# A change to a kernel

A Trainium2 kernel in Tile. Each change is traced through the code before it is run; then its result is given, and at the end why.

## The inputs

From the reference program:

~~~python
D_MODEL = 1024
BATCH = 1
SEQ = 512
DEPTH = 2
N_EVEN = (DEPTH + 1) // 2
N_ODD = DEPTH // 2
SB_HEADS = 8
SB_HEAD_DIM = 64
SB_WIDTH = SB_HEADS * SB_HEAD_DIM
QUERY_BLOCK = 128
POOL_WINDOWS = (2, 4, 8, 16)
POOL_WIDTH = D_MODEL - SB_WIDTH
POOL_GROUP = POOL_WIDTH // len(POOL_WINDOWS)
AB_IN_WIDTH = 3 * SB_WIDTH + POOL_WIDTH
SSM_WIDTH = D_MODEL
SSM_GROUP = 16
SSM_GROUPS = SSM_WIDTH // SSM_GROUP
SSM_STATE = 64
DT_MIN = 1e-3
DT_MAX = 1e-1
MEM_LEN = 256
XA_HEADS = 4
XA_HEAD_DIM = D_MODEL // XA_HEADS
D_FF = 2816
CONV_WIDTH = 3
EPS = 1e-6
kernel_name = "hybrid_stickbreak_pool_s5_block"
~~~

The reference program's inputs, by name, type and shape:

~~~text
x: float32 [1, 512, 1024]
mem: float32 [1, 256, 1024]
norm_mix: float32 [2, 1024]
norm_xattn: float32 [2, 1024]
norm_ffn: float32 [2, 1024]
norm_mem: float32 [1024]
norm_final: float32 [1024]
ab_w_in: float32 [1, 1024, 2048]
pool_w: float32 [1, 4, 128, 128]
pool_scale: float32 [1, 512]
ab_w_out: float32 [1, 1024, 1024]
ssm_w_in: float32 [1, 1024, 1024]
ssm_lam_re: float32 [1, 64, 64]
ssm_lam_im: float32 [1, 64, 64]
ssm_log_dt: float32 [1, 64]
ssm_b_re: float32 [1, 64, 64, 16]
ssm_b_im: float32 [1, 64, 64, 16]
ssm_c_re: float32 [1, 64, 16, 64]
ssm_c_im: float32 [1, 64, 16, 64]
ssm_d: float32 [1, 1024]
ssm_w_glu: float32 [1, 1024, 2048]
xa_w_q: float32 [2, 1024, 1024]
xa_w_kv: float32 [2, 1024, 2048]
xa_w_o: float32 [2, 1024, 1024]
ffn_w_up: float32 [2, 1024, 5632]
ffn_conv_w: float32 [2, 3, 5632]
ffn_conv_b: float32 [2, 5632]
ffn_w_down: float32 [2, 2816, 1024]
~~~

## The kernel

This version passes the check below. Parts that the changes do not touch are left out, as marked.

~~~python
import math
from contextlib import ExitStack, contextmanager
import concourse.bass as bass
import concourse.tile as tile
from concourse import mybir
from concourse._compat import with_exitstack
F32 = mybir.dt.float32
F32R = mybir.dt.float32r
I32 = mybir.dt.int32
BF16 = mybir.dt.bfloat16
AF = mybir.ActivationFunctionType
ALU = mybir.AluOpType
# ... lines 13 to 15 left out
KD = D // 128
# ... lines 17 to 19 left out
MEM = 256
# ... lines 21 to 53 left out
):
    nc = tc.nc
    V, A, G, T = nc.vector, nc.scalar, nc.gpsimd, nc.tensor
# ... lines 57 to 59 left out
    wp = ctx.enter_context(tc.tile_pool(name="wp", bufs=4))
    tp = ctx.enter_context(tc.tile_pool(name="tp", bufs=32))
# ... lines 62 to 70 left out
                pools[k] = st.enter_context(tc.tile_pool(name="ps" + k, bufs=v, space=PSUM, reuse_waits="tile"))
# ... lines 72 to 75 left out
        return pools["A"].tile([128, 512], F32, tag="ps", name=name)
# ... lines 77 to 87 left out
        return tp.tile([128, 512], dt, tag="t", name=name)
    def region(name):
        return tc.tile_pool(name=name, bufs=1, reuse_waits="tile")
    def copy_hi(o, i):
        A.activation(out=o, in_=i, func=AF.Copy)
    def sub_lo(o, i, hi):
        V.tensor_tensor(out=o, in0=i, in1=hi.bitcast(F32), op=ALU.subtract)
# ... lines 95 to 97 left out
        raw = wp.tile([128, 512], F32, tag="wr", name="wr")
# ... lines 99 to 135 left out
                raw = wp.tile([128, 512], F32, tag="wr", name="wr")
# ... lines 137 to 161 left out
    def sproj(ps, acts, n=512, first=True, last=True):
        k, nk = 0, len(acts)
        while k < nk:
            hi, lo = W.take()
            for q in range(hi.shape[1]):
                mm3(ps, hi[:, q, :], lo[:, q, :], acts[k][0][:, :n], acts[k][1][:, :n],
# ... lines 168 to 170 left out
        T.matmul(ps, lhsT=lh, rhs=rh, start=first, stop=False)
        T.matmul(ps, lhsT=lh, rhs=rl, start=False, stop=False)
        T.matmul(ps, lhsT=ll, rhs=rh, start=False, stop=last)
    def proj(ps, w, acts, n=512):
        for k in range(len(acts)):
            mm3(ps, w[k][0], w[k][1], acts[k][0][:, :n], acts[k][1][:, :n],
                k == 0, k == len(acts) - 1)
# ... lines 178 to 190 left out
    def gcol(idx, layer, m):
        c = goff[idx] + layer * KD + m
        return gcols[:, c:c + 1]
# ... lines 194 to 203 left out
        V.tensor_scalar(out=i[:, :n], in0=v.bitcast(I32), scalar1=1, scalar2=None, op0=ALU.logical_shift_right)
        V.tensor_scalar(out=y.bitcast(I32)[:, :n], in0=i[:, :n], scalar1=-1, scalar2=0x5F3759DF,
                        op0=ALU.mult, op1=ALU.add)
# ... lines 207 to 213 left out
        V.tensor_scalar(out=v[:, :n], in0=ss, scalar1=1.0 / D, scalar2=EPS, op0=ALU.mult, op1=ALU.add)
# ... lines 215 to 219 left out
        V.tensor_tensor(out=dg[:, :n, :], in0=ident.unsqueeze(1).to_broadcast([128, n, 128]),
                        in1=rc[:, :n].unsqueeze(2).to_broadcast([128, n, 128]), op=ALU.mult)
        return dg
    def norm_row(rc, n, perm=False, dst=None, dg=None):
# ... lines 224 to 229 left out
        if perm:
            A.activation(out=dst.rearrange("p (j k) -> p j k", j=8),
                         in_=pr.rearrange("p (k j) -> p j k", j=8), func=AF.Copy)
        else:
            A.activation(out=dst[:, :n * 128], in_=pr[:, :n * 128], func=AF.Copy)
        return dst
    class Norm:
        def __init__(self, idx, layer, perm=False, conv=True, stats=True):
            self.idx, self.layer, self.perm, self.conv, self.stats = idx, layer, perm, conv, stats
            self.acts = []
            if stats:
                self.acc = np_.tile([128, 512], F32, tag="acc", bufs=1, name="acc")
        def tile(self, m, ps=None):
            if self.conv:
                g = gcol(self.idx, self.layer, m)
# ... lines 245 to 251 left out
                A.activation(out=ho, in_=src, func=AF.Copy, scale=g)
                V.scalar_tensor_tensor(out=lo, in0=src, scalar=g, in1=ho.bitcast(F32), op0=ALU.mult, op1=ALU.subtract)
                self.acts.append((h, l))
# ... lines 255 to 271 left out
        V.tensor_tensor(out=xT[m], in0=xT[m], in1=ps, op=ALU.add)
# ... lines 273 to 280 left out
    def ssm_params(wide):
# ... lines 282 to 368 left out
        tt(cs1, cs1, t1, ALU.subtract)
        V.reciprocal(out=den, in_=den)
# ... lines 371 to 374 left out
        def cmul(outr, outi, ar, ai, br, bi, n=1):
# ... lines 376 to 380 left out
            gtt(outr, outr, t, ALU.subtract)
# ... lines 382 to 398 left out
        for (dst, x1, x2, op) in ((gr, nre, li[:, 0, :], ALU.add), (gi, li[:, 0, :], nre, ALU.subtract)):
# ... lines 400 to 410 left out
        gtt(gr[:, 1:8, :], gr[:, 1:8, :], t, ALU.subtract)
# ... lines 412 to 424 left out
        for n, (src, s0, s1, rev) in enumerate(((gr, 1.0, 1.0, True), (gi, -1.0, 1.0, True),
# ... lines 426 to 433 left out
            A.activation(out=w[0:64], in_=ps[0:64], func=AF.Copy, scale=s0)
            A.activation(out=w[64:128], in_=ps[0:64], func=AF.Copy, scale=s1)
            nc.scalar.dma_start(out=d_pw[n], in_=w)
        yield
        ps = psC("psmu")
# ... lines 439 to 441 left out
        for half in range(2):
            o = slice(half * 64, half * 64 + 64)
            A.activation(out=mu8[o], in_=ps[0:64, 0:64], func=AF.Copy)
            A.activation(out=ph8[o, 0], in_=ps[0:64, 64:128], func=AF.Copy)
            A.activation(out=ph8[o, 1], in_=ps[0:64, 128:192], func=AF.Copy, scale=1.0 - 2.0 * half)
    def ssm_tables(rg):
        for b in range(NB):
# ... lines 449 to 454 left out
            while n < 63:
# ... lines 456 to 463 left out
                G.tensor_tensor(out=dst[0], in0=dst[0], in1=tq[:, :, :c], op=ALU.subtract)
# ... lines 465 to 485 left out
    def ssm_prep_ops(rg, at):
        pB, pBi = (rg.tile([128, 8, 64], F32, tag=f"pw{q}", name="pB") for q in range(2))
        pC, pCi = (rg.tile([128, 9, 64], F32, tag=f"pw{2 + q}", name="pC") for q in range(2))
        def raw_load(src, order, c_major):
# ... lines 490 to 494 left out
            def turn(c0):
# ... lines 496 to 500 left out
                at(1, lambda: A.activation(out=o1, in_=ps, func=AF.Copy))
                at(1, lambda: A.activation(out=o2[0:64], in_=ps[64:128], func=AF.Copy))
                at(1, lambda: A.activation(out=o2[64:128], in_=ps[0:64], func=AF.Copy))
# ... lines 504 to 523 left out
        ps = psC("psds")
        tr(ps[0:16, 0:64], dsk, 64)
        at(1, lambda: A.activation(out=dcol, in_=ps[0:16, 0:64], func=AF.Copy))
# ... lines 527 to 535 left out
        for b in range(2 * NB):
# ... lines 537 to 554 left out
            def keep(gs=gs, big=big, st=st):
                A.activation(out=bz[:, gs, :], in_=big[:, :, :, 7], func=AF.Copy)
                st["w"] = rg.tile([128, 512], F32, tag="ev", bufs=2, name="wi")
                A.activation(out=st["w"], in_=st["ps"], func=AF.Copy)
# ... lines 559 to 565 left out
        for b in range(2 * NB):
# ... lines 567 to 572 left out
                return t[:, 0:9, gs].rearrange("p m g -> p g m").unsqueeze(3).to_broadcast(sh)
            V.tensor_tensor(out=big, in0=vb(c1), in1=vp(pC), op=ALU.mult)
            yield
            V.tensor_tensor(out=bt, in0=vb(c2), in1=vp(pCi), op=ALU.mult)
            yield
            V.tensor_tensor(out=big, in0=big, in1=bt, op=ALU.add)
            st = {}
            def d_part(d, b):
                return d[b // 2][:, (b % 2) * 512:(b % 2) * 512 + 512]
            def evw(name):
                return rg.tile([128, 4, 16, 8], F32, tag="ev", bufs=2, name=name)
            def wout(big=big, st=st):
                st["wo"] = evw("wo")
                A.activation(out=st["wo"], in_=big[:, :, 1:9, :].rearrange("p g j c -> p g c j"), func=AF.Copy)
            def put_wout(b=b, st=st):
                nc.gpsimd.dma_start(out=d_part(d_wout, b), in_=st["wo"].rearrange("p a b c -> p (a b c)"))
            def taps(b=b, big=big, st=st):
                st["ps"] = psC("psk")
                for q in range(4):
                    T.matmul(st["ps"][0:16, q * 128:(q + 1) * 128], lhsT=bz[:, b * 4 + q, :],
                             rhs=big[:, q, 0:8, :], start=True, stop=True)
            def keep(st=st):
                st["kt"] = rg.tile([16, 4, 8, 16], F32, tag="kt", bufs=1, name="kt")
                A.activation(out=st["kt"].rearrange("p a b c -> p (a b c)"), in_=st["ps"][0:16, :], func=AF.Copy)
            def spread(b=b, gs=gs, st=st):
                kt = st["kt"]
                dd = rg.tile([16, 4, 16], F32, tag="dd", bufs=2, name="dd")
                G.tensor_tensor(out=dd, in0=ident[0:16, 0:16].unsqueeze(1).to_broadcast([16, 4, 16]),
                                in1=dcol[:, gs].unsqueeze(2).to_broadcast([16, 4, 16]), op=ALU.mult)
                G.tensor_tensor(out=kt[:, :, 0, :], in0=kt[:, :, 0, :], in1=dd, op=ALU.add)
                ktf = kt.rearrange("p g t c -> p g (t c)")
                for j in range(8):
                    nc.gpsimd.dma_start(out=tzs[b % 2][j:128:8, :, j * 16:128], in_=ktf[:, :, 0:128 - j * 16])
            def band(b=b, st=st):
                st["wt"] = evw("wtt")
                A.activation(out=st["wt"], in_=tzs[b % 2].rearrange("p g (j c) -> p g c j", j=8), func=AF.Copy)
            def put_band(b=b, st=st):
                nc.gpsimd.dma_start(out=d_part(d_t, b), in_=st["wt"].rearrange("p a b c -> p (a b c)"))
            for n, f in ((2, wout), (3, taps), (3, put_wout), (4, keep), (4, spread), (9, band), (10, put_band)):
                at(n, f)
            yield
    class KV:
        @staticmethod
        def weights(layer, kinds=(0, 0)):
            w = xa_w_kv[layer]
            keys = [(w[k * 512:(k + 1) * 512, m * 128:(m + 1) * 128].rearrange("(k p) c -> p k c", p=128), kinds[k])
                    for m in range(KD) for k in range(2)]
            vals = [(w[k * 128:(k + 1) * 128, c:c + 512].unsqueeze(1), k % 2) for c in (D, D + 512) for k in range(KD)]
            return keys + vals
        def __init__(self, pool):
            self.pool = pool
        def load(self):
            self.mr = []
            for i in range(2):
                r = self.pool.tile([128, 1024], F32, tag=f"vl{i}", name="mrow")
                nc.scalar.dma_start(out=r, in_=mem[0, i * 128:(i + 1) * 128, :])
                self.mr.append(r)
        def square(self, q):
            if q == 0:
                self.ss = np_.tile([128, 4], F32, tag="ssm", bufs=1, name="ssm")
            i, c = q // 2, q % 2
            A.activation(out=ttile("mj", F32), in_=self.mr[i][:, c * 512:(c + 1) * 512], func=AF.Square,
                         accum_out=self.ss[:, 2 * c + i:2 * c + i + 1])
        def stats(self):
            ss = self.ss
            V.tensor_tensor(out=ss[:, 0:2], in0=ss[:, 0:2], in1=ss[:, 2:4], op=ALU.add)
            rc = norm_cols(ss[:, 0:2], 2)
            V.tensor_copy(rm[:, 0:2], rc[:, 0:2])
            self.dg = norm_diag(rc, 2, ttile("dgm", F32))
        def row(self):
            norm_row(None, 2, dst=rmb, dg=self.dg)
        def acts(self, m0=0, m1=KD):
            if m0 == 0:
                self.ma = []
            for m in range(m0, m1, 2):
                ps = psC("psm")
                for q in range(2):
                    for i in range(2):
                        tr(ps[:, q * MEM + i * 128:q * MEM + (i + 1) * 128],
                           self.mr[i][:, (m + q) * 128:(m + q + 1) * 128])
                for q in range(2):
                    t = ttile("mem")
                    h, l = t[:, 0:MEM], t[:, MEM:2 * MEM]
                    g, p = gcol(3, 0, m + q), ps[:, q * MEM:(q + 1) * MEM]
                    A.activation(out=h, in_=p, func=AF.Copy, scale=g)
                    V.scalar_tensor_tensor(out=l, in0=p, scalar=g, in1=h.bitcast(F32), op0=ALU.mult, op1=ALU.subtract)
                    self.ma.append((h, l))
            if m1 < KD:
                return
            self.kh = self.pool.tile([128, KD, MEM], F32R, tag="kh", name="kh")
            self.kl = self.pool.tile([128, KD, MEM], F32R, tag="kl", name="kl")
        def k(self, m2):
            ps = psB("psk")
            for i in range(2):
                sproj(ps[:, i * MEM:(i + 1) * MEM], self.ma, MEM)
            f = np_.tile([128, 512], F32, tag="ev", bufs=2, name="kf")
            V.tensor_tensor(out=f.rearrange("p (a b) -> p a b", a=2), in0=ps.rearrange("p (a b) -> p a b", a=2),
                            in1=rmb.unsqueeze(1).to_broadcast([128, 2, MEM]), op=ALU.mult)
            hv = self.kh[:, 2 * m2:2 * m2 + 2, :].rearrange("p a b -> p (a b)")
            lv = self.kl[:, 2 * m2:2 * m2 + 2, :].rearrange("p a b -> p (a b)")
            copy_hi(hv, f)
            sub_lo(lv, f, hv)
        def v_steps(self, half, n=8):
            cs_ = slice(half * 512, half * 512 + 512)
            st = {}
            def step(k0):
                if k0 == 0:
                    st[0] = [psB("psv") for _ in range(2)]
                pv = st[0]
                for k in range(k0, k0 + n):
                    wh, wl = W.take()
                    mh, ml = self.ma[k]
                    for i in range(2):
                        sl = slice(i * 128, (i + 1) * 128)
                        mm3(pv[i], mh[:, sl], ml[:, sl], wh[:, 0, :], wl[:, 0, :], k == 0, k == KD - 1)
                if k0 + n == KD:
                    if half == 0:
                        self.vh = [self.pool.tile([128, D], F32R, tag=f"vh{i}", name="vh") for i in range(2)]
                        self.vl = [self.pool.tile([128, D], F32R, tag=f"vl{i}", name="vl") for i in range(2)]
                    for i in range(2):
                        A.activation(out=self.vh[i][:, cs_], in_=pv[i], func=AF.Copy, scale=rm[:, i:i + 1])
                        V.scalar_tensor_tensor(out=self.vl[i][:, cs_], in0=pv[i], scalar=rm[:, i:i + 1],
                                               in1=self.vh[i][:, cs_].bitcast(F32), op0=ALU.mult, op1=ALU.subtract)
            return [lambda k0=k0: step(k0) for k0 in range(0, KD, n)]
        def v(self, half):
            for f in self.v_steps(half):
                f()
        def all(self):
            return self.kh, self.kl, self.vh, self.vl
    NG1 = 3
    def glu_col(i):
        return (i + 1) % 2 * KD + i // 2
    def ssm_weights():
        kw = KV.weights(1)
        for b in range(NB):
            W.cols(ssm_w_in[0], b)
            if b >= 4:
                W.todo += kw[4 * (b - 4):4 * (b - 3)]
        W.todo += kw[16:]
        for i in range(NG1):
            W.cols(ssm_w_glu[0], glu_col(i), 0, 6)
        for i in range(NG1):
            W.cols(ssm_w_glu[0], glu_col(i), 6, 2)
        for i in range(NG1, 2 * KD):
            W.cols(ssm_w_glu[0], glu_col(i))
    def ffn_weights(layer):
        for hf in range(2):
            for j in range(hf * NH, (hf + 1) * NH):
                W.cols(ffn_w_up[layer], j)
                W.cols(ffn_w_up[layer], NF + j)
            for m in range(KD):
                W.cols(ffn_w_down[layer], m, hf * NH, NH)
    def xattn_weights(layer):
        for m in range(KD):
            W.cols(xa_w_q[layer], m)
        for k0 in (0, 4):
            for m in range(4):
                W.cols(xa_w_o[layer], m, k0, 4)
        for m in range(4, KD):
            W.cols(xa_w_o[layer], m)
    mix = [None] * KD
    rm = cst.tile([128, 4], F32, name="rm")
    rmb = cst.tile([128, MEM], F32, name="rmb")
    kv0 = tc.alloc_tile_pool(name="kv0", bufs=1, reuse_waits="tile")
    halves = kv0.tile([128, 512], BF16, tag="halves", name="halves")
    w_in = ab_w_in[0]
    for k in range(KD):
        W.add(w_in[k * 128:(k + 1) * 128, 1024:1536].unsqueeze(1))
    for c in (0, 4, 15, 1, 14, 5, 2, 13, 12, 6, 3, 7):
        W.cols(w_in, c)
# ... lines 743 to 771 left out
    with tc.tile_pool(name="rg0", bufs=1, reuse_waits="tile") as rg, tc.manual_schedule():
# ... lines 773 to 820 left out
        def x_keep(m):
            if m % 2:
                A.activation(out=xT[m], in_=xps[m], func=AF.Copy)
# ... lines 824 to 830 left out
        def v_step(k, rows_=range(4)):
# ... lines 832 to 836 left out
            xh, xl = n_mix0.acts[k]
# ... lines 838 to 876 left out
        V.tensor_reduce(out=ss0, in_=ssb, op=ALU.add, axis=AX.X)
# ... lines 878 to 882 left out
    with region("rgA1") as rg, tc.manual_schedule():
        def rt(tag, bufs, name, dt=F32):
            return rg.tile([128, 512], dt, tag=tag, bufs=bufs, name=name)
        vh, vl = [], []
        for i in range(4):
            h = rt("v", 8, "vh", F32R)
            l = rt("v", 8, "vl", F32R)
            A.activation(out=h, in_=pv[i], func=AF.Copy, scale=rcol0[:, i:i + 1])
            V.scalar_tensor_tensor(out=l, in0=pv[i], scalar=rcol0[:, i:i + 1], in1=h.bitcast(F32),
                                   op0=ALU.mult, op1=ALU.subtract)
# ... lines 893 to 895 left out
        def qk_tile(name, scale):
            ps = psB("psqk")
            sproj(ps, n_mix0.acts)
# ... lines 899 to 901 left out
            V.scalar_tensor_tensor(out=f, in0=ps, scalar=scale, in1=rbc0[0], op0=ALU.mult, op1=ALU.mult)
# ... lines 903 to 917 left out
        def sb_z(h):
# ... lines 919 to 942 left out
            for b in (1, 2, 0):
# ... lines 944 to 949 left out
                G.tensor_tensor(out=ll[:, :w], in0=e[:, :w], in1=hh[:, :w].bitcast(F32), op=ALU.subtract)
                st[b] = (ps, hh, ll)
            hst[h] = st
        def sb_f(h):
# ... lines 954 to 967 left out
            for b in (1, 2, 0):
# ... lines 969 to 973 left out
                V.tensor_tensor(out=ll[:, :w], in0=ps[:, :w], in1=hh[:, :w].bitcast(F32), op=ALU.subtract)
                st[b] = (hh, ll)
        def sb_p(h):
# ... lines 977 to 980 left out
            for j in range(4):
                b, c = PLACE[j]
                ws = slice(c, c + S - 128 * j)
                mm3(po[:, 128 * j:S], vh[j][:, hp * 128:(hp + 1) * 128], vl[j][:, hp * 128:(hp + 1) * 128],
                    st[b][0][:, ws], st[b][1][:, ws], j == 0, j == 3)
            if h % 2 == 0:
                mix[hp] = (ttile("mh"), ttile("ml"))
            mh, ml = mix[hp]
            copy_hi(mh[rr, :], po[rr, :])
            V.tensor_tensor(out=ml[rr, :], in0=po[rr, :], in1=mh[rr, :].bitcast(F32), op=ALU.subtract)
        pool_p = {}
        def pool_in(g):
            ps = psB("psu")
            sproj(ps, n_mix0.acts)
            w = WINS[g]
            u = ttile("pu", F32)
            V.tensor_tensor(out=u, in0=ps, in1=rbc0[0], op=ALU.mult)
            pool_p[g] = u
        def pool_sum(g):
            u, w = pool_p[g], WINS[g]
            cur, d = u, 1
            while d < w:
                nx = ttile("pd", F32)
                G.tensor_copy(nx[:, 0:d], cur[:, 0:d])
                G.tensor_tensor(out=nx[:, d:512], in0=cur[:, d:512], in1=cur[:, 0:512 - d], op=ALU.add)
                cur, d = nx, 2 * d
            G.tensor_tensor(out=cur[:, 0:16], in0=cur[:, 0:16], in1=cs[:, C_EDGE + 16 * g:C_EDGE + 16 * g + 16], op=ALU.mult)
            pw = np_.tile([128, 128], F32, tag="pw", bufs=1, name="pw")
            nc.scalar.dma_start(out=pw, in_=pool_w[0, g])
            pool_p[g] = (u, cur, pw)
        def pool_fin(g):
            u, cur, pw = pool_p[g]
            w = WINS[g]
            p = np_.tile([128, 512], F32, tag="ev", bufs=2, name="pf")
            V.tensor_tensor(out=p[:, 0:16], in0=cur[:, 0:16], in1=u[:, 0:16], op=ALU.subtract)
            V.scalar_tensor_tensor(out=p[:, 16:512], in0=cur[:, 16:512], scalar=1.0 / w, in1=u[:, 16:512],
                                   op0=ALU.mult, op1=ALU.subtract)
            pool_p[g] = (p, pw)
        def pool_mm(g):
            p, pw = pool_p[g]
            po = psB("pspo")
            T.matmul(po, lhsT=pw, rhs=p, start=True, stop=True)
            h, l = ttile("mh"), ttile("ml")
            sc = gcols[:, goff[5] + g:goff[5] + g + 1]
            A.activation(out=h, in_=po, func=AF.Copy, scale=sc)
            V.scalar_tensor_tensor(out=l, in0=po, scalar=sc, in1=h.bitcast(F32), op0=ALU.mult, op1=ALU.subtract)
            mix[4 + g] = (h, l)
        n_xa0 = Norm(1, 0)
        def ab_out(m):
            order = (4, 5, 6, 7, 0, 1, 2, 3)
            ps = psB("psab")
            sproj(ps, [mix[c] for c in order])
            return ps
        step()
        def seq(*fs):
            for f in fs:
                if type(f) is int:
                    step(f)
                else:
                    f()
        fin = lambda: step(30)
        vv = {}
        def va(q):
            if not vv:
                vv[0], vv[1] = kvm.v_steps(0, 4), kvm.v_steps(1, 4)
            vv[q // 2][q % 2]()
        v_ = lambda q: (lambda: va(q))
        q_ = lambda p: (lambda: qk_tile(("q", p), 0.125))
        sq = lambda q: (lambda: kvm.square(q))
        k_ = lambda p: (lambda: qk_tile(("k", p), 1.0))
        z_ = lambda h: (lambda: sb_z(h))
        f_ = lambda h: (lambda: sb_f(h))
        p_ = lambda h: (lambda: sb_p(h))
        u_ = lambda g: (lambda: pool_in(g))
        ud = lambda g: (lambda: pool_sum(g))
        uf = lambda g: (lambda: pool_fin(g))
        um = lambda g: (lambda: pool_mm(g))
        kk = lambda m: (lambda: kvm.k(m))
        acts = lambda q: (lambda: kvm.acts(2 * q, 2 * q + 2))
        seq(1, q_(0), sq(0), sq(1), k_(0), 1, u_(3), 1, z_(0), ud(3), sq(2), q_(1), u_(2), uf(3), sq(3), 1)
# ... lines 1061 to 1067 stand in the diff
        seq(f_(7), v_(2), v_(3), p_(7))
        for m in range(KD):
            ps = ab_out(m)
            residual(m, ps)
            n_xa0.tile(m)
    def xattn(rg, layer, norm, kv, nxt):
        kh, kl, vh, vl = kv
        st = {"q": [], "o": [], "rc": None, "rbc": None}
        ps_, pts, pt = {}, {}, {}
        def q_tile():
            ps = psA("psq")
            sproj(ps, norm.acts)
            if st["rc"] is None:
                st["rc"] = norm.stats_cols()
            elif len(ps_) == 2:
                st["rbc"] = norm_row(st["rc"], 4)
            ps_[len(ps_)] = ps
        def q_out():
            i = len(st["q"])
            f = np_.tile([128, 512], F32, tag="ev", bufs=2, name="qf")
            V.scalar_tensor_tensor(out=f, in0=ps_[i], scalar=1.0 / 16.0, in1=st["rbc"], op0=ALU.mult, op1=ALU.mult)
            a = rg.tile([128, 512], F32R, tag="xq", bufs=8, name="xqh")
            b = rg.tile([128, 512], F32R, tag="xq", bufs=8, name="xql")
            copy_hi(a, f)
            sub_lo(b, f, a)
            st["q"].append((a, b))
        def q_full():
            q_tile()
            q_out()
        def scores(h):
            for half in range(2):
                ps = psA("pssc")
                for i in range(2):
                    tk = slice((2 * half + i) * 128, (2 * half + i + 1) * 128)
                    for d in range(2):
                        qh, ql = st["q"][2 * h + d]
                        mm3(ps[:, i * MEM:(i + 1) * MEM], qh[:, tk], ql[:, tk],
                            kh[:, 2 * h + d, :], kl[:, 2 * h + d, :], d == 0, d == 1)
                mx = rg.tile([128, 2], F32, tag="mx", bufs=4, name="mx")
                sm = rg.tile([128, 2], F32, tag="sm", bufs=4, name="sm")
                V.tensor_reduce(out=mx, in_=ps.rearrange("p (a b) -> p a b", a=2), op=ALU.max, axis=AX.X, negate=True)
                p = rg.tile([128, 2, MEM], F32, tag="p", bufs=4, name="p")
                for i in range(2):
                    A.activation(out=p[:, i, :], in_=ps[:, i * MEM:(i + 1) * MEM], func=AF.Exp,
                                 bias=mx[:, i:i + 1], accum_out=sm[:, i:i + 1])
                pts[h, half] = (p, sm)
            for half in range(2):
                p, sm = pts[h, half]
                V.reciprocal(out=sm, in_=sm)
                for i in range(2):
                    V.tensor_scalar(out=p[:, i, :], in0=p[:, i, :], scalar1=sm[:, i:i + 1], scalar2=None, op0=ALU.mult)
        def turn(h):
            pt[h] = []
            for mt in range(2):
                ps = psA("pspt")
                for half in range(2):
                    p, _ = pts[h, half]
                    for i in range(2):
                        tk = slice((2 * half + i) * 128, (2 * half + i + 1) * 128)
                        tr(ps[:, tk], p[:, i, mt * 128:(mt + 1) * 128])
                a = rg.tile([128, 512], F32R, tag="pt", bufs=4, name="pth")
                b = rg.tile([128, 512], F32R, tag="pt", bufs=4, name="ptl")
                copy_hi(a, ps)
                sub_lo(b, ps, a)
                pt[h].append((a, b))
        def values(h):
            for d in range(2):
                ps = psA("pspv")
                cc = slice((2 * h + d) * 128, (2 * h + d + 1) * 128)
                for mt in range(2):
                    mm3(ps, vh[mt][:, cc], vl[mt][:, cc], pt[h][mt][0], pt[h][mt][1], mt == 0, mt == 1)
                a, b = ttile("oh"), ttile("ol")
                copy_hi(a, ps)
                sub_lo(b, ps, a)
                st["o"].append((a, b))
        NP = 4
        op = {}
        def o_first(m):
            op[m] = psA("pso")
            sproj(op[m], st["o"][0:4], last=False)
# ... lines 1148 to 1183 left out
    def ffn(rg, layer, norm, hid_extra, tail):
        acts = norm.acts
# ... lines 1186 to 1194 left out
        def up_conv(t):
            nonlocal rbc
            ps = psB("psup")
            proj(ps, cur[0], acts)
# ... lines 1199 to 1204 left out
            A.activation(out=c, in_=u, func=AF.Identity, scale=cwcol(layer, 2, t), bias=cbcol(layer, t))
# ... lines 1206 to 1235 left out
                    raw = wp.tile([128, 512], F32, tag="wr", name="wr")
# ... lines 1237 to 1243 left out
    def ffn_side(rg, layer, norm, hid_extra, nxt, side):
        acts = norm.acts
# ... lines 1246 to 1248 left out
        def conv(t, ps):
# ... lines 1250 to 1252 left out
            A.activation(out=c, in_=u, func=AF.Identity, scale=cwcol(layer, 2, t), bias=cbcol(layer, t))
# ... lines 1254 to 1266 left out
        def up(t):
            ps = psB("psup")
            sproj(ps, acts)
# ... lines 1270 to 1314 left out
    def finish(hid, late):
# ... lines 1316 to 1318 left out
        def mm(th, m):
# ... lines 1320 to 1337 left out
            V.tensor_scalar(out=xg[th, m], in0=xs, scalar1=gcol(4, 0, m), scalar2=None, op0=ALU.mult)
# ... lines 1339 to 1344 left out
        def scales(th):
# ... lines 1346 to 1360 left out
            A.activation(out=y, in_=t, func=AF.Exp, scale=-0.5)
# ... lines 1362 to 1365 left out
        def put(th, rc):
            for i in range(2):
                for c in range(2):
                    o_ = ttile("orow", F32)
                    if c:
                        A.activation(out=o_, in_=po[th][i][c], func=AF.Copy, scale=rc[:, i:i + 1])
# ... lines 1372 to 1402 left out
    def ssm(rg, norm, nxt, kvm):
        def rt(tag, bufs, name, dt=F32):
# ... lines 1405 to 1430 left out
        def u_mm(b):
            ps = psB("psu")
            sproj(ps, norm.acts)
# ... lines 1434 to 1442 left out
        def p1(b):
# ... lines 1444 to 1449 left out
            A.activation(out=xs[0:64], in_=px[64:128], func=AF.Copy)
            A.activation(out=xs[64:128], in_=px[0:64], func=AF.Copy)
            A.activation(out=mub[:, :, 1:64], in_=mu8[:, b * 8:b * 8 + 8].unsqueeze(2).to_broadcast([128, 8, 63]), func=AF.Copy)
# ... lines 1453 to 1460 left out
        def p2(b):
# ... lines 1462 to 1464 left out
            A.activation(out=gsw[0:64], in_=gg[64:128], func=AF.Copy)
            A.activation(out=gsw[64:128], in_=gg[0:64], func=AF.Copy)
            V.tensor_tensor(out=gg, in0=gg, in1=tb[:, 0, :], op=ALU.mult)
            V.tensor_tensor(out=gsw, in0=gsw, in1=tb[:, 1, :], op=ALU.mult)
            V.tensor_tensor(out=hbs[b % 2][:, :, 1:65], in0=gg.rearrange("p (g k) -> p g k", g=8),
                            in1=gsw.rearrange("p (g k) -> p g k", g=8), op=ALU.subtract)
# ... lines 1471 to 1491 left out
        with tc.manual_schedule():
# ... lines 1493 to 1498 left out
            ac = lambda q: (lambda: kvm.acts(2 * q, 2 * q + 2))
            lx = lambda b: (lambda: load_x(b))
            ly = lambda b: (lambda: load_y(b))
            um = lambda b: (lambda: u_mm(b))
# ... lines 1503 to 1511 left out
            def seq(*fs):
                for f in fs:
                    f()
            seq(lx(0), kvm.load, um(0), st, um(1), row, uo(0), sg(0), uo(1), sg(1), lx(1), ly(0), um(2), ac(0), uo(2), sg(2), um(3), ac(1), ac(2), ac(3), lx(2), ly(1))
            seq(x1(0), x2(0), uo(3), lx(3), ly(2))
            seq(x1(1), um(4), uo(4), x2(1), x3(0), lx(4), ly(3), sg(3), yl(0), kk(0))
            seq(x1(2), um(5), uo(5), x2(2), x3(1), ly(4), sg(4), kk(1), yl(1))
            seq(x1(3), um(6), uo(6), x2(3), x3(2), lx(5), yl(2), sg(5), kk(2))
            seq(x1(4), um(7), uo(7), x2(4), x3(3), lx(6), sg(6), x4(0), yl(3))
            seq(x1(5), ly(5), kk(3), vs_(0), x2(5), x3(4), ly(6), lx(7), sg(7), yl(4), x4(1), vs_(1))
            seq(x1(6), vs_(2), x2(6), x3(5), ly(7), yl(5), x4(2), x4(3), vs_(3))
            seq(x1(7), vs_(4), x2(7), x3(6), yl(6), vs_(5), x4(4), vs_(6), x3(7), yl(7), x4(5), vs_(7), x4(6))
# ... lines 1524 to 1549 left out
        if dbg is not None and name in dbg:
# ... lines 1551 to 1581 left out
    bk.enter_context(banks(A=3, B=4, C=1))
# ... lines 1583 to 1609 left out
~~~

## The check

Each version is built for the chip and then run in the instruction-level simulator with its race detector on. The run must end, and the outputs must be finite and agree with the reference within bounds. A version can fail by a data race, a semaphore race, a deadlock, NaN or inf, wrong values, a read of memory that it has not written, or a refusal by the build. The simulator fills memory that was never written with NaN and refuses most reads of bytes that still belong to an earlier tile. Tile gives a tile its slot at its first write; tiles of one tag take their slots in the order in which the code first writes them, while other ready work may be reordered; a deadlock over slots is found when the kernel is built. The race detector takes semaphore waits and drains, with what follows from them, as order. Queue order serves between TensorE's matmuls and transposes, except in the row-tile case below; on another engine it does not order a compute instruction's write after an earlier compute instruction's read, whatever the distance. It also counts as data races, when nothing orders them, two engines on one PSUM bank and 32-partition quadrant, reads included; two matmuls from different row tiles of one tiling mode into one bank and quadrant; and two Pool instructions in which different Q7 cores both read or both write the same 16 partitions, the cores being counted from each operand's start partition. A wait on an engine's compute instruction covers its earlier compute instructions. Most reads of SBUF or PSUM bytes last written under another tensor's name are refused, padding included.

## Change 1, to the kernel above

~~~diff
--- before.py
+++ after.py
@@ -1061,7 +1061,7 @@
         seq(f_(0), z_(1), k_(1), p_(0), 1, 1)
         seq(f_(1), ud(2), z_(2), um(3), q_(2), uf(2), 1, p_(1), u_(1), um(2))
         seq(f_(2), kvm.stats, ud(1), z_(3), 1, u_(0), 1, uf(1), kvm.row, k_(2), 1, 1, 1, turn_on, p_(2))
-        seq(f_(3), 1, um(1), 1, ud(0), 1, 1, q_(3), 1, z_(4), 1, 1, acts(0), acts(1), k_(3), 1, acts(2), p_(3), acts(3))
+        seq(f_(3), 1, um(1), 1, ud(0), 1, 1, acts(0), 1, z_(4), 1, 1, acts(1), q_(3), 1, acts(2), p_(3), acts(3), k_(3))
         seq(f_(4), fin, uf(0), z_(5), kk(0), p_(4), um(0), kk(1))
         seq(f_(5), z_(6), kk(2), p_(5), kk(3), v_(0))
         seq(f_(6), z_(7), v_(1), p_(6))
~~~

### Trace

1. The diff has one hunk, one line of `seq(...)` in region `rgA1`, under `tc.manual_schedule()`.
   - `q_(3)` moves from before `z_(4)` to after `acts(1)`.
   - `acts(0)` moves ahead of `z_(4)`.
   - `k_(3)` moves from between `acts(1)` and `acts(2)` to the end, after `acts(3)`.
   - The count of bare `1` steps stays at eight. Touched: the weight queue `W`, the `psB` and `psC` banks, and tag `t` of `tp` (`bufs=32`).

2. Does the weight order still match? `W.cols` queues columns 0, 4, 15, 1, 14, 5, 2, 13, 12, 6, 3, 7, which is q0, k0, u3, q1, u2, k1, q2, u1, u0, k2, q3, k3. Takers before this line end with `u_(0)` and `k_(2)`. In the new line `q_(3)` takes column 3 and `k_(3)` column 7. `kvm.acts` calls `tr`, `psC` and `ttile`, with no `W.take()`. `kk(0)` follows on the next line. The pairing holds.

3. Are heads read before they are made? `z_(4)` is head 4, pair 2, made by `q_(2)` and `k_(2)` on earlier lines. Pair 3 is first needed by `z_(6)`, two lines later. `acts` reads `self.mr`, already squared by `sq(0)` to `sq(3)`, and `gcols`. No read precedes its writer here.

4. Does tag `t` still have room? `ttile` is `tp.tile([128, 512], dt, tag="t", name=name)`, so every call shares 32 slots. The holders when the changed line reaches its first `acts`:
   - `n_mix0.acts`: `self.acts.append((h, l))` for 8 values of m, 16 tiles. The allocation line inside `Norm.tile` is left out; one slot per h and per l is taken from the matching 512-column F32R tiles used elsewhere. Each `sproj(ps, n_mix0.acts)` reads all of them.
   - `mix[0]` from `p_(0)`: 2. `mix[1]` from `p_(2)`: 2. `mix[7]` from `um(3)`: 2. `mix[6]` from `um(2)`: 2. `mix[5]` from `um(1)` in this line: 2. These live until `ab_out`.
   - `pool_in(0)` gives `u`, and `pool_sum(0)` with a window of 2 runs its loop once (d = 1, then 2) and gives one `nx`. Both are read by `uf(0)` on the next line: 2.
   - The `mj` and `dgm` tiles have had their last use by `kvm.row`; the pool tiles of groups 1 to 3 by `uf`.
   The sum is 16 + 10 + 2 = 28.

5. Each `acts(q)` is `kvm.acts(2 * q, 2 * q + 2)`: one trip over m and two trips of `t = ttile("mem")`, so 2 tiles. They stay in `self.ma` for `kvm.k` and `v_steps`.
   - Old order: `acts(0)` 30, `acts(1)` 32, then `k_(3)`, the last reader of `n_mix0.acts`, frees 16; `acts(2)` 18, `acts(3)` 20. The peak is exactly 32, which agrees with `bufs=32` and supports the count of 16.
   - New order: `acts(0)` 30, `acts(1)` 32, `q_(3)` frees nothing because `k_(3)` still reads the same 16, and `acts(2)` asks for tiles 33 and 34.

6. Can something else free a slot before `acts(2)`? `p_(3)` has h = 3, which is odd, so it reuses `mix[1]` and neither allocates nor ends a tile. `uf(0)`, which would end `u` and `nx`, is on the next line, as are `um(0)` and `kk(0)`. Only `k_(3)` can free slots, and it is now behind `acts(2)`, `p_(3)` and `acts(3)`.

7. Could `k_(3)` run ahead while `acts(2)` waits? The first write to the `mem` tile is the ScalarE `A.activation(out=h, in_=p, ...)`. The region is under `tc.manual_schedule()`, so later ScalarE work, including `copy_hi(mh[rr, :], po[rr, :])` of `p_(3)`, stands behind it. On TensorE the `acts(3)` transposes need a `psC` bank that the stalled activation must drain; this region's bank count is left out, so that link alone is not certain. The region is under `tc.manual_schedule()`, which takes the written order, and slots of one tag go out in code order. The slot request therefore precedes the instructions whose completion would satisfy it.

8. Other places: PSUM tiles in the moved calls are ordinary pool tiles, operands and engines are unchanged, and no new name or shape appears. No race or illegal operand shows.

9. Weighing: the tag overflow at `acts(2)` rests on counts that meet the pool size exactly in the old order and pass it by two in the new one. It depends on slot order, not on timing, so the build should meet it first as a slot deadlock. The remaining doubt is the left-out allocation in `Norm.tile` and the handling of manual order. The forecast is a deadlock.

Verdict before the run: it deadlocks (chance of passing: 7 in 100).

### Result

The version deadlocked.

~~~text
DeadlockException: Deadlock detected!
Tile wr_1704 (needed by I-1705, InstDMACopy from kernel.py::137) is waiting for a slot of tag 'wr' (without tag= or offset=, a tile's tag is its name) of pool 'wp' (bufs=4); all of that tag's slots are held by wr_1427, wr_1461, wr_1479, wr_1686.
Tile psm_1764 (needed by I-1765, InstMatmult from kernel.py::179) is waiting for a slot of tag 'ps' of pool 'psX' (bufs=8); all of that tag's slots are held by psm_1670, psm_1738, pso_1749, psqk_1681, pssp_1729, psz_1607, psz_1622, psz_1632.
Tile mem_1678 (needed by I-1679, InstActivation from kernel.py::657) is waiting for a slot of tag 't' of pool 'tp' (bufs=32); all of that tag's slots are held by mats_259, mem_1597, mem_1600, mem_1675, mh_1060, mh_1170, mh_1279, mh_1519, mh_1560, ml_1061, ml_1171, ml_1280, ml_1520, ml_1561, pd_1573, pu_1441, xh_276, xh_304, xh_325, xh_359, xh_393, xh_426, xh_459, xh_492, xl_277, xl_305, xl_326, xl_360, xl_394, xl_427, xl_460, xl_493.
If the tiles on a line above must be live at the same time, raise bufs= for their tag or give some of them another tag.
  line 1606, in kernel: with tile.TileContext(nc) as tc:
~~~

## Why change 1 failed

Another version passed the same check. Against the failing version:

~~~diff
--- before.py
+++ after.py
@@ -653,10 +653,12 @@
                 for q in range(2):
                     t = ttile("mem")
                     h, l = t[:, 0:MEM], t[:, MEM:2 * MEM]
-                    g, p = gcol(3, 0, m + q), ps[:, q * MEM:(q + 1) * MEM]
-                    A.activation(out=h, in_=p, func=AF.Copy, scale=g)
-                    V.scalar_tensor_tensor(out=l, in0=p, scalar=g, in1=h.bitcast(F32), op0=ALU.mult, op1=ALU.subtract)
+                    A.activation(out=h, in_=ps[:, q * MEM:(q + 1) * MEM], func=AF.Copy, scale=gcol(3, 0, m + q))
                     self.ma.append((h, l))
+                for q in range(2):
+                    h, l = self.ma[m + q]
+                    V.scalar_tensor_tensor(out=l, in0=ps[:, q * MEM:(q + 1) * MEM], scalar=gcol(3, 0, m + q),
+                                           in1=h.bitcast(F32), op0=ALU.mult, op1=ALU.subtract)
             if m1 < KD:
                 return
             self.kh = self.pool.tile([128, KD, MEM], F32R, tag="kh", name="kh")
@@ -1061,7 +1063,7 @@
         seq(f_(0), z_(1), k_(1), p_(0), 1, 1)
         seq(f_(1), ud(2), z_(2), um(3), q_(2), uf(2), 1, p_(1), u_(1), um(2))
         seq(f_(2), kvm.stats, ud(1), z_(3), 1, u_(0), 1, uf(1), kvm.row, k_(2), 1, 1, 1, turn_on, p_(2))
-        seq(f_(3), 1, um(1), 1, ud(0), 1, 1, acts(0), 1, z_(4), 1, 1, acts(1), q_(3), 1, acts(2), p_(3), acts(3), k_(3))
+        seq(f_(3), 1, um(1), 1, ud(0), 1, 1, q_(3), 1, z_(4), 1, 1, acts(0), acts(1), k_(3), 1, acts(2), acts(3), p_(3))
         seq(f_(4), fin, uf(0), z_(5), kk(0), p_(4), um(0), kk(1))
         seq(f_(5), z_(6), kk(2), p_(5), kk(3), v_(0))
         seq(f_(6), z_(7), v_(1), p_(6))
~~~

Tag `t` of `tp` runs out while the tiles that would free it still wait for `k_(3)`. The 32 holders are 16 `xh`/`xl`, ten `mh`/`ml`, `pu`, `pd`, `mats_259` and three `mem`. The fourth `mem` tile, `mem_1678`, is the second of `acts(1)`; its first write is ScalarE's `A.activation(out=h, in_=p, ...)`, I-1679. The 16 `xh`/`xl` tiles end only after `sproj(ps, n_mix0.acts)` of `k_(3)`, which the change puts after `acts(2), p_(3), acts(3)`.

TensorE reaches `psm_1764`, by its place a transpose of `acts(3)`, and finds the eight `psX` slots held, among them by `psm_1670` and `psm_1738`. `psm_1670` is read by I-1679 itself, and `psm_1738` by ScalarE activations behind it. So ScalarE waits for `k_(3)`, `k_(3)` stands behind `psm_1764`, and `psm_1764` waits for ScalarE. The DMA for `wr_1704` is likely held up because weight conversions stand behind the same stall.

The second hunk cures this: `k_(3)` directly follows `acts(1)`, so its matmuls need no work of `acts(2)` or `acts(3)`, as in the original order. The rule, first-write slots of one tag in code order with each engine in its written order, comes from the check's text and the region's `tc.manual_schedule()`, and agrees with the message.

On a chip. The build stops while the instructions are being ordered, so no program exists and nothing reaches a chip.

The trace in hindsight. Steps 5 to 7 decided it: `k_(3)` alone ends 16 tiles and now comes too late. Step 4, "The sum is 28", is false: `mats_259` makes 29. Step 5, new order, "`acts(0)` 30, `acts(1)` 32" is false: 31 and 33, so the blocked tile is the second of `acts(1)`; "`acts(2)` asks for tiles 33 and 34" is false too, since `acts(1)` already asks for the 33rd. Its old peak of "exactly 32" is likely also false, with a `mem` tile waiting for a nearby `k_(3)`; the last reader of `mats` is not printed. Steps 6, 7 and 9 repeat the place `acts(2)`, and step 9's counts that "meet the pool size exactly in the old order and pass it by two in the new one" repeat the same miscount. The message settles step 7's doubt: the transpose of `acts(3)` does lack a PSUM slot. Step 4's count of 16 rested on left-out lines and is confirmed.

To carry over. When a call that is the last reader of many tiles moves later in a manual order, check which engine stalls on the first full tag and whether the releasing instruction stands behind work that needs that stalled engine. Count holders that no printed line shows as possible.
